# A change to a kernel

A Trainium2 kernel in Tile. Each change is traced through the code before it is run; then its result is given, and at the end why.

## The inputs

From the reference program:

~~~python
D_MODEL = 1024
BATCH = 1
SEQ = 1024
DEPTH = 1
HEAD_DIM = 64
N_HEADS = D_MODEL // HEAD_DIM
NSA_HEADS = N_HEADS // 2
SB_HEADS = N_HEADS - NSA_HEADS
NSA_KV_GROUPS = 2
NSA_REP = NSA_HEADS // NSA_KV_GROUPS
CMP_BLOCK = 32
CMP_STRIDE = 16
CMP_HIDDEN = 256
SEL_BLOCK = 64
SEL_TOP = 8
SEL_QBLK = 32
WINDOW = 512
QBLK = 128
N_BUCKETS = 32
MAX_DISTANCE = 128
D_FF = 2816
CONV_WIDTH = 3
EPS = 1e-6
NEG_INF = -1e30
FORCED_BONUS = 1e6
NSA_WIDTH = NSA_HEADS * HEAD_DIM
SB_WIDTH = SB_HEADS * HEAD_DIM
KV_WIDTH = NSA_KV_GROUPS * HEAD_DIM
GATE_WIDTH = NSA_HEADS * 3
IN_SPLIT_SIZES = (NSA_WIDTH, KV_WIDTH, KV_WIDTH, KV_WIDTH, KV_WIDTH, KV_WIDTH, KV_WIDTH,
                  GATE_WIDTH, SB_WIDTH, SB_WIDTH, SB_WIDTH)
IN_COLS = sum(IN_SPLIT_SIZES)
kernel_name = 'hybrid_nsa_stickbreaking_convffn'
_drawn_inputs = setup_inputs
def setup_inputs(seed: int = 0) -> dict:
    key = jax.random.key(seed)
    ks = jax.random.split(key, 24)
    f32 = jnp.float32
    L = DEPTH
    def normal(k, shape, scale):
        return jax.random.normal(k, shape, f32) * scale
    def gain(k, shape):
        return 1.0 + 0.02 * jax.random.normal(k, shape, f32)
    return {
        'x': normal(ks[0], (BATCH, SEQ, D_MODEL), 1.0),
        'norm1_w': gain(ks[1], (L, D_MODEL)),
        'w_in': normal(ks[2], (L, D_MODEL, IN_COLS), D_MODEL ** -0.5),
        'cmp_pos_k': normal(ks[3], (L, CMP_BLOCK, HEAD_DIM), 0.1),
        'cmp_pos_v': normal(ks[4], (L, CMP_BLOCK, HEAD_DIM), 0.1),
        'cmp_k_w1': normal(ks[5], (L, CMP_BLOCK * HEAD_DIM, CMP_HIDDEN), (CMP_BLOCK * HEAD_DIM) ** -0.5),
        'cmp_k_w2': normal(ks[6], (L, CMP_HIDDEN, HEAD_DIM), CMP_HIDDEN ** -0.5),
        'cmp_v_w1': normal(ks[7], (L, CMP_BLOCK * HEAD_DIM, CMP_HIDDEN), (CMP_BLOCK * HEAD_DIM) ** -0.5),
        'cmp_v_w2': normal(ks[8], (L, CMP_HIDDEN, HEAD_DIM), CMP_HIDDEN ** -0.5),
        'gate_b': normal(ks[9], (L, GATE_WIDTH), 0.01),
        'nsa_out_norm_w': gain(ks[10], (L, NSA_WIDTH)),
        'sb_out_norm_w': gain(ks[11], (L, SB_WIDTH)),
        'w_out': normal(ks[12], (L, D_MODEL, D_MODEL), D_MODEL ** -0.5),
        'norm2_w': gain(ks[13], (L, D_MODEL)),
        'w_up': normal(ks[14], (L, D_MODEL, 2 * D_FF), D_MODEL ** -0.5),
        'conv_w': normal(ks[15], (L, CONV_WIDTH, 2 * D_FF), CONV_WIDTH ** -0.5),
        'conv_b': normal(ks[16], (L, 2 * D_FF), 0.01),
        'w_down': normal(ks[17], (L, D_FF, D_MODEL), D_FF ** -0.5),
        'rel_bias': normal(ks[18], (N_BUCKETS, NSA_HEADS), 0.1),
        'final_norm_w': gain(ks[19], (D_MODEL,)),
    }
def setup_inputs(seed=0):
    import zlib
    import numpy as np
    out = dict(_drawn_inputs(seed))
    spreads = {}
    factors = {'cmp_pos_k': 3.007,
     'gate_b': 8.0,
     'nsa_out_norm_w': 5.094,
     'sb_out_norm_w': 5.092,
     'norm2_w': 4.769,
     'conv_b': 8.0,
     'final_norm_w': 2.848}
    for name, (base, spread) in spreads.items():
        noise = np.random.default_rng([zlib.crc32(name.encode()), seed]).standard_normal(out[name].shape)
        drawn = base * np.exp(spread * noise) if base else spread * noise
        out[name] = jnp.asarray(drawn.astype(out[name].dtype))
    for name, factor in factors.items():
        out[name] = (out[name] * factor).astype(out[name].dtype)
    return out
~~~

## The kernel

This version passes the check below. Parts that the changes do not touch are left out, as marked.

~~~python
import math
from contextlib import ExitStack
import numpy as np
import concourse.bass as bass
import concourse.tile as tile
from concourse import mybir
from concourse.masks import make_identity
F32 = mybir.dt.float32
F32R = mybir.dt.float32r
BF16 = mybir.dt.bfloat16
I32 = mybir.dt.int32
AF = mybir.ActivationFunctionType
ALU = mybir.AluOpType
AX = mybir.AxisListType
PSUM = bass.MemoryType.PSUM
DRAM = bass.MemoryType.DRAM
P = 128
T = 1024
DM = 1024
KT = DM // P
NB = T // P
HD = 64
G = 2
R = 4
NBKT = 32
MAXD = 128
NCMP = 63
FF = 2816
NF = FF // P
EPS = 1e-6
NEG = -1e30
# ... lines 32 to 38 stand in the diff
    nf = np.maximum(n, 1).astype(np.float32)
    lb = half + (np.log(nf / np.float32(half)) / np.float32(math.log(MAXD / half))
                 * np.float32(NBKT - half)).astype(np.int32)
    lb = np.minimum(lb, NBKT - 1)
# ... lines 43 to 53 stand in the diff
    def __init__(self, tc, a, ctx):
        self.tc, self.nc, self.a, self.ctx = tc, tc.nc, a, ctx
        self.n = 0
        self.turn = {}
        self.alias = {}
        self.pp = ctx.enter_context(tc.tile_pool(name="pp", bufs=2, space=PSUM))
        self.small = ctx.enter_context(tc.tile_pool(name="small", bufs=2))
        self.const = ctx.enter_context(tc.tile_pool(name="const", bufs=1))
        self.dram = ctx.enter_context(tc.tile_pool(name="dram", bufs=1, space=DRAM))
# ... lines 63 to 65 left out
    def pool(self, name, side="left"):
        return self.tc.tile_pool(name=name, bufs=1, side=side, reuse_waits="tile")
    BUFS = {"mm": 2, "z": 3, "tr": 2, "o": 1}
    def ps(self, tag):
        cyc = self.alias.get(tag)
        if cyc:
            self.turn[tag] = (self.turn.get(tag, -1) + 1) % len(cyc)
            tag = cyc[self.turn[tag]]
        return self.pp.tile([P, 512], F32, tag=tag, name=self.uid("ps_" + tag), bufs=self.BUFS[tag])
    def tl(self, pool, shape, tag, bufs=1, dt=F32):
        return pool.tile(shape, dt, tag=tag, name=self.uid(tag), bufs=bufs)
    def st(self, shape, tag, bufs=2, dt=F32):
        return self.tl(self.small, shape, tag, bufs, dt)
    def constants(self):
        nc, a, const = self.nc, self.a, self.const
        self.ident = const.tile([P, P], F32, name="ident")
        make_identity(nc, self.ident)
        self.identb = const.tile([P, P], BF16, name="identb")
        nc.vector.tensor_copy(self.identb, self.ident)
        self.ii = const.tile([P, HD], F32, name="ii")
        nc.vector.tensor_add(self.ii, self.ident[:, 0:HD], self.ident[:, HD:P])
        self.zero = const.tile([P, 1], F32, name="zero")
        nc.vector.memset(self.zero, 0.0)
        mk = const.tile([P, P], F32, name="sbmask_f")
        nc.vector.memset(mk, 0.0)
        nc.gpsimd.affine_select(mk, mk, pattern=[[-1, P]], compare_op=ALU.is_gt, fill=NEG, base=0,
                                channel_multiplier=1)
        self.sbmask = const.tile([P, P], BF16, name="sbmask")
# ... lines 94 to 118 stand in the diff
        y = self.st([P, 16], "ry", 4)[:, :n]
        t = self.st([P, 16], "rt", 4)[:, :n]
        nc.vector.tensor_scalar(v, ss, scale, EPS, op0=ALU.mult, op1=ALU.add)
        nc.vector.tensor_scalar(y.bitcast(I32), v.bitcast(I32), -0.5, 1597463007.0, op0=ALU.mult, op1=ALU.add)
        for _ in range(3):
            nc.vector.scalar_tensor_tensor(t, y, -0.5, v, op0=ALU.mult, op1=ALU.mult)
            nc.vector.tensor_mul(t, t, y)
            nc.vector.scalar_tensor_tensor(y, t, 1.5, y, op0=ALU.add, op1=ALU.mult)
        return y
    def evac_hl(self, hi, lo, src, scale=None):
        nc = self.nc
        if scale is None:
            nc.scalar.activation(hi, src, AF.Copy)
            nc.vector.tensor_sub(lo, src, f(hi))
        else:
            nc.scalar.activation(hi, src, AF.Copy, scale=scale)
            nc.vector.scalar_tensor_tensor(lo, src, scale, f(hi), op0=ALU.mult, op1=ALU.subtract)
    def split_w(self, raw, hi, lo):
        nc = self.nc
        nc.scalar.activation(hi, raw, AF.Copy)
        nc.gpsimd.tensor_sub(lo, raw, f(hi))
    def load_cols(self, pool, src, c0, bufs=2, rbufs=2, parts=1):
        out = []
        n = KT // parts
        for i in range(parts):
            raw = self.tl(pool, [P, n, P], "wr", rbufs)
            hi = self.tl(pool, [P, n, P], "wh", bufs, F32R)
            lo = self.tl(pool, [P, n, P], "wl", bufs, F32R)
            self.nc.sync.dma_start(raw, src.rearrange("(k p) c -> p k c", p=P)[:, i * n:(i + 1) * n, c0:c0 + P])
            self.split_w(raw, hi, lo)
            out += [(hi[:, k, :], lo[:, k, :]) for k in range(n)]
        return out
    def mm3(self, out, pairs, fill=None):
        for _ in self.mm3_steps(out, pairs):
            if fill is not None:
                next(fill, None)
    def mm3_steps(self, out, pairs):
        nc = self.nc
        last = len(pairs) - 1
        for i, (lh, ll, rh, rl) in enumerate(pairs):
            nc.tensor.matmul(out, lh, rh, start=(i == 0), stop=False)
            nc.tensor.matmul(out, lh, rl, start=False, stop=False)
            nc.tensor.matmul(out, ll, rh, start=False, stop=(i == last))
            yield
    def transpose_in(self, blocks, hi, lo, scales):
        for _ in self.transpose_steps(blocks, hi, lo, scales):
            pass
    def transpose_steps(self, blocks, hi, lo, scales):
        nc = self.nc
        for k in range(KT):
            pt = self.ps("tr")
            for j in range(4):
                nc.tensor.transpose(pt[:, j * P:(j + 1) * P], blocks[j][k], self.ident)
            self.evac_hl(hi(k), lo(k), pt.rearrange("p (j t) -> p j t", j=4), scales[:, k:k + 1])
            yield
    def proj_t(self, w, uh, ul, evac):
        for c in range(2):
            pm = self.ps("mm")
            s = slice(c * 512, c * 512 + 512)
            self.mm3(pm, [(w[k][0], w[k][1], uh[:, k, s], ul[:, k, s]) for k in range(KT)])
            evac(c, pm)
    def evac_q(self, places, pm):
        nc = self.nc
        for e in range(2):
            own, oth = slice(64 * e, 64 * e + 64), slice(64 - 64 * e, 128 - 64 * e)
            q = places[e]
            src = pm[own, :]
            if len(q.shape) == 3:
                src = src.rearrange("p (j t) -> p j t", j=q.shape[1])
            nc.scalar.activation(q[own], src, AF.Copy, scale=0.125)
            nc.vector.scalar_tensor_tensor(q[oth], src, 0.125, f(q[own]), op0=ALU.mult, op1=ALU.subtract)
    def evac_k(self, ka, kb, c, pm):
        nc = self.nc
        s = slice(c * 512, c * 512 + 512)
        for e in range(2):
            own, oth = slice(64 * e, 64 * e + 64), slice(64 - 64 * e, 128 - 64 * e)
            nc.scalar.activation(ka[e][own, s], pm[own, :], AF.Copy)
            nc.scalar.activation(ka[e][oth, s], pm[own, :], AF.Copy)
            nc.vector.tensor_sub(kb[e][own, s], pm[own, :], f(ka[e][own, s]))
            nc.vector.tensor_sub(kb[e][oth, s], pm[own, :], f(ka[e][own, s]))
    def head_norm(self, sq, o, out):
        for _ in self.head_norm_steps(sq, o, out):
            pass
    def head_norm_steps(self, sq, o, out):
        nc = self.nc
        n, m = o.shape[1], o.shape[2]
        nc.gpsimd.tensor_mul(sq, o, o)
        yield
        yield
        ss = self.st([P, 16], "hss", 2)
        nc.vector.tensor_reduce(ss[:, :n * m].rearrange("p (a b) -> p a b", a=n), sq, axis=AX.X, op=ALU.add)
        r = self.rstd(ss[:, :n * m], n * m, 1.0 / HD)
# ... lines 211 to 220 stand in the diff
                yield from self.mm3_steps(pm, [w[k] + (uh[:, k, s], ul[:, k, s]) for k in range(KT)])
                evac(c, pm)
# ... lines 223 to 231 stand in the diff
        for c in range(2):
            pt = self.ps("tr")
            for j in range(4):
                kb = 4 * c + j
                nc.tensor.transpose(pt[:, j * P:(j + 1) * P], vt[:, kb * P:(kb + 1) * P], self.ident)
            src = pt.rearrange("p (j h d) -> p j h d", j=4, h=2)
            for e in range(2):
                v = V[e][:, 4 * c:4 * c + 4, :]
                self.evac_hl(v[:, :, 0:HD], v[:, :, HD:P], src[:, :, e, :])
        ops += [V, ka, kb_, qs]
        yield
    def sb_attend(self, p, ops, work, mx):
        osb = self.tl(work, [P, NB, 2, HD], "osb")
        units = []
        for e in range(2):
            for m in range(NB // 2):
                nk = 2 * m + 2
                u = {"e": e, "m": m, "carry": [None, None], "o": None}
                bs = list(range(nk, 0, -4))
                for b1 in bs:
                    units.append((u, max(0, b1 - 4), b1, b1 == bs[0], b1 == bs[-1]))
        aux = []
        for i in range(len(units) + self.SB_LAG):
            gens = []
            if i < len(units):
                gens.append(self.sb_front(ops, work, units[i]))
            if i >= self.SB_LAG:
                gens.append(self.sb_back(ops, work, units[i - self.SB_LAG], osb, mx, p, aux))
            while gens:
                for gen in list(gens):
                    if next(gen, self) is self:
                        gens.remove(gen)
# ... lines 264 to 267 left out
        for gen in aux:
            yield from gen
    SB_LAG = 2
    def sb_front(self, ops, work, chunk):
        nc = self.nc
        u, b0, b1, _, _ = chunk
        V, ka, kb_, qs = ops
        e, m, carry = u["e"], u["m"], u["carry"]
        A = u[b1] = self.tl(work, [P, 2, 512], "A", 4)
        for j in range(2):
            qb = 2 * m + j
            be = min(b1, qb + 1)
            w = (be - b0) * P
            n = max(w, 256)
            lq = qs[e][:, qb * P:(qb + 1) * P]
            tt = self.tl(work, [P, 513], "tt", 4)
            z = self.ps("z")
            ks = slice(b0 * P, b0 * P + n)
            diag = be == qb + 1
            nc.tensor.matmul(z[:, :n], lq, ka[e][:, ks], start=True, stop=False)
            nc.tensor.matmul(z[:, :n], lq, kb_[e][:, ks], start=False, stop=not diag)
# ... lines 289 to 292 left out
            if carry[j] is None:
# ... lines 294 to 297 left out
            nc.vector.tensor_tensor_scan(rev, rev, rev, 1.0 if carry[j] is None else carry[j],
                                         op0=ALU.mult, op1=ALU.bypass)
            carry[j] = tt[:, 0:1]
            nc.gpsimd.tensor_mul(A[:, j, 0:w], A[:, j, 0:w], tt[:, 1:w + 1])
            if be < b1:
                nc.gpsimd.memset(A[:, j, w:w + P], 0.0)
            yield
    def sb_back(self, ops, work, chunk, osb, mx, p, aux):
        nc = self.nc
        u, b0, b1, first, last = chunk
        e, m = u["e"], u["m"]
        V = ops[0][e]
# ... lines 310 to 315 stand in the diff
                for j in range(2):
                    c0 = (k0 + kk - b0) * P
                    nc.tensor.transpose(pt[:, kk * 256 + j * P:kk * 256 + (j + 1) * P], A[:, j, c0:c0 + P], self.ident)
# ... lines 319 to 331 stand in the diff
        ot = self.tl(work, [P, 256], "ot", 2)
        self.nc.scalar.activation(ot, o[:, :256], AF.Copy)
        yield
        self.finish(ot, osb[:, 2 * m:2 * m + 2, e, :])
        yield
        if m == NB // 2 - 1:
            sq = self.tl(work, [P, 513], "tt", 4)[:, 0:512].rearrange("p (b h d) -> p b h d", h=1, d=HD)
            yield from self.head_norm_steps(
                sq, osb[:, :, e:e + 1, :],
                mx[:, :, p * P + HD * e:p * P + HD * e + HD].rearrange("p b (h d) -> p b h d", h=1))
    def finish(self, ot, out):
        nc = self.nc
        pt = self.ps("tr")
# ... lines 345 to 386 stand in the diff
        kvc = pool.tile([P, 2, G, HD], F32, name="kvc")
        nc.sync.dma_start(kvc, self.kvc_d)
        self.kca, self.kcb = (pool.tile([P, G, 256], F32R, name=n) for n in ("kca", "kcb"))
        self.vca = pool.tile([P, G, P], F32R, name="vca")
        nc.vector.memset(f(self.kca), 0.0)
        nc.vector.memset(f(self.kcb), 0.0)
        self.evac_hl(self.kca[:, :, 0:HD], self.kcb[:, :, 0:HD], kvc[:, 0])
        self.evac_hl(self.vca[:, :, 0:HD], self.vca[:, :, HD:P], kvc[:, 1])
        self.bnear = pool.tile([P, 8, 256], F32, name="bnear")
        nc.sync.dma_start(self.bnear, self.bnear_d)
        self.bcmp = pool.tile([P, 8, 120], F32, name="bcmp")
        nc.sync.dma_start(self.bcmp, self.bcmp_d)
        self.mwin = pool.tile([P, 384], F32, name="mwin")
        nc.vector.memset(self.mwin, 0.0)
        nc.gpsimd.affine_select(self.mwin[:, :P], self.mwin[:, :P], pattern=[[1, P]], compare_op=ALU.is_gt,
                                fill=NEG, base=0, channel_multiplier=-1)
        self.score = pool.tile([P, 4, 16], F32, name="score")
        nc.vector.memset(self.score, 0.0)
        for i in range(4):
            for hf in range(2):
                cur = 2 * (i + 4) + hf
                rows = slice(64 * hf, 64 * hf + 64)
                nc.vector.memset(self.score[rows, i, 0:1], 1e6)
                nc.vector.memset(self.score[rows, i, cur - 1:cur + 1], 1e6)
                if cur < 15:
                    nc.vector.memset(self.score[rows, i, cur + 1:16], NEG)
    def compress(self, cp, wp, uh, ul):
        nc, a = self.nc, self.a
        kvc = self.tl(cp, [P, 2, G, HD], "kvc")
        nc.vector.memset(kvc, 0.0)
        for kv, c0 in enumerate((C_KC, C_VC)):
            src = self.tl(cp, [P, T], "kct")
            w = self.load_cols(wp, a["w_in"], c0, bufs=3, rbufs=2, parts=2)
# ... lines 420 to 426 stand in the diff
            pos = self.tl(cp, [32, 2, HD], "pos")
            for i in range(2):
                nc.sync.dma_start(pos[:, i, :], a[f"cmp_pos_{name}"])
            w2 = self.tl(cp, [P, 2, 2, HD], "w2")
            for i in range(2):
                nc.sync.dma_start(w2[:, :, i, :], a[f"cmp_{name}_w2"].rearrange("(t p) d -> p t d", p=P))
            pt = self.ps("tr")
            nc.tensor.transpose(pt[:, :32], pos.rearrange("p i d -> p (i d)"), self.ident[:32, :32])
            post = self.tl(cp, [P, 32], "post")
            nc.vector.tensor_copy(post, pt[:, :32])
            w1 = a[f"cmp_{name}_w1"].rearrange("(a p) h -> p a h", p=P)
            ph = self.ps("mm")
            for hb in range(2):
                blk = self.tl(cp, [P, 8, G, NCMP], "blk", 2)
                for g in range(G):
                    rows = slice(64 * g, 64 * g + 64)
                    sv = src[rows, :]
                    for par in range(2):
                        off = 16 * hb + par
                        x = bass.AP(tensor=sv.tensor, offset=sv.offset + off, ap=[sv.ap[0], [2, 8], [16, NCMP]])
                        pv = post[rows, off:16 * hb + 16:2][:, :, None].to_broadcast([64, 8, NCMP])
                        nc.vector.tensor_add(blk[64 * par:64 * par + 64, :, g, :], x, pv)
                for i in range(8):
                    if i % 2 == 0:
                        w1t = self.tl(cp, [P, 2, 256], "w1", 3)
# ... lines 452 to 457 stand in the diff
            pt = self.ps("tr")
            for t in range(2):
                nc.tensor.transpose(pt[:, 126 * t:126 * t + 126], hid[:, t * P:(t + 1) * P], self.ident[:126, :126])
            ht = self.tl(cp, [P, 2, G, P], "ht")
            nc.gpsimd.memset(ht, 0.0)
            sv = pt[:, :252].rearrange("p (t g n) -> p t g n", t=2, g=G)
            for i in range(2):
                nc.vector.tensor_copy(ht[:, :, :, 64 * i:64 * i + NCMP], sv)
            pk = self.ps("mm")
# ... lines 467 to 481 left out
    def logits(self, work, g, hp, qb, kA, kB, first, masks, near, tag, width, res):
        nc = self.nc
        L = (qb + 1 - first) * P
        nlo = max(qb - 1, 0) * P
        far = nlo - first * P
# ... lines 487 to 494 left out
        for i in range(2):
# ... lines 496 to 499 left out
            for (p0, p1) in pieces:
                n = max(p1 - p0, 256)
                k0 = first * P + p0
                z = self.ps("z")
                nc.tensor.matmul(z[:, :n], lq, kA[:, k0:k0 + n], start=True, stop=False)
                nc.tensor.matmul(z[:, :n], lq, kB[:, k0:k0 + n], start=False, stop=True)
                self.ttr(lg[i][:, p0:p1], z[:, :p1 - p0], masks(k0, k0 + p1 - p0), prev, mx[:, i, slot:slot + 1])
# ... lines 507 to 509 left out
            if i == 0:
                zn = self.ps("z")
# ... lines 512 to 523 left out
    def softmax(self, lg, mx, L, gate):
        nc = self.nc
        s = self.st([P, 2], "s", 4)
        for i in range(2):
            nc.scalar.activation(lg[i][:, :L], lg[i][:, :L], AF.Exp, scale=-1.0, bias=mx[:, i, 3:4],
                                 accum_out=s[:, i:i + 1])
            yield
        r = self.st([P, 2], "r", 4)
        nc.vector.reciprocal(r, s)
        for i in range(2):
            nc.gpsimd.tensor_scalar(lg[i][:, :L], lg[i][:, :L], r[:, i:i + 1], gate[:, i:i + 1],
                                    op0=ALU.mult, op1=ALU.mult)
            yield
# ... lines 537 to 542 stand in the diff
            for i in range(n):
                for h in range(2):
                    nc.tensor.transpose(pt[:, i * 256 + h * P:i * 256 + (h + 1) * P],
                                        lg[h][:, (i0 + i) * P:(i0 + i + 1) * P], self.ident)
# ... lines 547 to 558 stand in the diff
        lc = self.tl(work, [P, R, HD], "lc", 2)
        for h2 in range(2):
            z = self.ps("z")
            for i in range(2):
                lq = self.qn[:, qb, g * R + 2 * h2 + i, :]
                zo = z[:, i * 256:(i + 1) * 256]
# ... lines 565 to 567 left out
            nc.vector.tensor_add(lc[:, 2 * h2:2 * h2 + 2, :],
                                 z.rearrange("p (i n) -> p i n", i=2)[:, :, 0:HD],
                                 self.bcmp[:, hh:hh + 2, 56 - 8 * qb:120 - 8 * qb])
            yield
        nm = self.st([P, R], "nmc", 2)
        nc.vector.tensor_reduce(nm, lc, axis=AX.X, op=ALU.max, negate=True)
        s = self.st([P, R], "sc", 2)
        for h in range(R):
            nc.scalar.activation(lc[:, h, :], lc[:, h, :], AF.Exp, bias=nm[:, h:h + 1], accum_out=s[:, h:h + 1])
        if qb == 0:
            nc.gpsimd.affine_select(lc, lc, pattern=[[0, R], [-16, HD]], compare_op=ALU.is_ge, fill=0.0,
                                    base=-31, channel_multiplier=1)
        r = self.st([P, R], "rc", 2)
# ... lines 581 to 584 left out
        if qb >= 4:
            isum = self.st([P, 65], "isum", 2)
            nc.vector.memset(isum[:, 0:1], 0.0)
            nc.vector.tensor_reduce(isum[:, 1:65], lc.rearrange("p h n -> p n h"), axis=AX.X, op=ALU.add)
            imp = self.st([P, 16], "imp", 2)
# ... lines 590 to 617 left out
        pt = self.ps("tr")
        for h in range(R):
            nc.tensor.transpose(pt[:, h * P:(h + 1) * P], f(pc[:, h, :]), self.ident)
        ph = self.tl(work, [P, 512], "pch", 2, F32R)
# ... lines 622 to 624 left out
    def sparse(self, work, mxs):
# ... lines 626 to 628 left out
        cmp_of, rows, acc = {}, {}, {}
        aux = []
        on = {}
        def drain(gen):
            for _ in gen:
                pass
        def front(job):
# ... lines 636 to 638 left out
            if br == "win":
                first = max(qb - 4, 0)
# ... lines 641 to 648 left out
        def middle(job):
            lg, mx, L, gate, _ = rows[job]
            yield from self.softmax(lg, mx, L, gate)
        def back(job):
            qb, g, hp, br = job
            lg, _, L, _, first = rows.pop(job)
            if br == "win":
                o = acc[(qb, g, hp)] = self.ps("o")
                ph = cmp_of[(qb, g)][3]
# ... lines 658 to 663 left out
        def rest(qb, g, hp, o):
# ... lines 665 to 672 left out
            if g == 1 and hp == 1:
                nrm = self.tl(self.nt, [P, 512], "nb", 2).rearrange("p (o h d) -> p o h d", o=1, d=HD)
# ... lines 675 to 710 left out
        for gen in aux:
# ... lines 712 to 718 left out
        for k0 in self.KORDER[::2]:
# ... lines 720 to 739 left out
    def out_first(self, work, mxs):
# ... lines 741 to 752 left out
        for tb in range(3):
# ... lines 754 to 756 left out
        for i, k in enumerate(self.KORDER):
            for tb in range(3):
                if i == 0:
                    pms[tb] = self.ps("z")
                self.out_product(pms[tb], w, tb, [k])
                yield
            next(load, None)
# ... lines 764 to 766 left out
        for tb in range(3):
            nc.vector.tensor_add(mxs[:, tb, :], pms[tb], mxs[:, tb, :])
        for tb in range(3, NB):
            pm = self.ps("z")
            for k in self.KORDER:
                self.out_product(pm, w, tb, [k])
                yield
            nc.vector.tensor_add(mxs[:, tb, :], pm, mxs[:, tb, :])
    MID, LAG = 1, 3
    def row_transpose(self, rows, out):
        nc = self.nc
        pt = self.ps("tr")
        for k in range(4):
            nc.tensor.transpose(pt[:, k * P:(k + 1) * P], rows[:, k * P:(k + 1) * P], self.ident)
        src = pt.rearrange("p (k t) -> p k t", k=4)
        self.evac_hl(out[:, 0:4, :], out[:, 4:8, :], src)
    def run(self):
        nc, a, tc, ctx = self.nc, self.a, self.tc, self.ctx
        self.constants()
        hr = ctx.enter_context(self.pool("hright", "right"))
        mxs = hr.tile([P, NB, 512], F32, name="mxs")
        st_u = ExitStack()
        up = st_u.enter_context(self.pool("up"))
        uh = up.tile([P, KT, T], F32R, name="uh")
# ... lines 791 to 819 stand in the diff
                        fill = self.sb_project(p + 1, wp, stk[1 - p % 2], vp, uh, ul, nxt)
                    else:
# ... lines 822 to 829 stand in the diff
            st_a.close()
            st_b.close()
        nq = ctx.enter_context(self.pool("nq", "right"))
        self.qn = nq.tile([P, NB, 8, P], F32R, name="qn")
        self.nt = ctx.enter_context(self.pool("nt", "right"))
        self.mts = nq.tile([P, NB, 8, P], F32R, name="mts")
# ... lines 836 to 838 left out
        nsap = st_attn.enter_context(self.pool("nsap", "right"))
        self.vs = nsap.tile([P, NB, G, P], F32R, name="vs")
        self.vw = nsap.tile([P, NB, G, P], F32R, name="vw")
        self.gates = nsap.tile([P, NB, 24], F32, name="gates")
        w_in = a["w_in"]
        with self.pool("wv") as wv:
            for src, ka, kb in ((C_KW, self.kwa, self.kwb), (C_KS, self.ksa, self.ksb)):
                self.proj_t(self.load_cols(wp, w_in, src, bufs=3, parts=2), uh, ul,
                            lambda c, pm, ka=ka, kb=kb: self.evac_k(ka, kb, c, pm))
            self.project_v(wv, uh, ul)
            for p in range(4):
                self.proj_t(self.load_cols(wp, w_in, C_QN + p * P, bufs=3, parts=2), uh, ul,
                            lambda c, pm, p=p: self.evac_q(
                                [self.qn[:, 4 * c:4 * c + 4, 2 * p + e, :] for e in range(2)], pm))
        st_u.close()
        self.alias = {"tr": ["tr", "tr", "mm"], "o": ["o", "mm"]}
        with self.pool("tabs") as tabs, self.pool("nw") as work, self.pool("lgs") as self.lgs:
            self.load_tables(tabs)
# ... lines 857 to 862 stand in the diff
        for i, sv in enumerate(src):
            nc.scalar.activation(junk, sv, AF.Square, accum_out=ss[:, i:i + 1])
        if len(src) == 2:
            nc.vector.tensor_add(ss[:, 0:1], ss[:, 0:1], ss[:, 1:2])
        return ss[:, 0:1]
    def normalise(self, src, dst):
        nc = self.nc
        r = self.rstd(self.square_sums(dst[0], src), 1, 1.0 / DM)
        for sv, dv in zip(src, dst):
            nc.vector.tensor_scalar(dv, sv, r[:, 0:1], None, op0=ALU.mult)
    def project_v(self, pool, uh, ul):
        nc, a = self.nc, self.a
        n = 2 * P + 24
        src = a["w_in"].rearrange("(k p) c -> p k c", p=P)
        hi, lo = [], []
        for i in range(2):
            h_ = pool.tile([P, 4, n], F32R, tag="wh", name=self.uid("wh"), bufs=2)
            l_ = pool.tile([P, 4, n], F32R, tag="wl", name=self.uid("wl"), bufs=2)
            for j in range(4):
# ... lines 882 to 886 left out
                hi.append(h_[:, j, :])
                lo.append(l_[:, j, :])
        gb = pool.tile([P, 24], F32, name="gb", bufs=1)
        nc.sync.dma_start(gb, a["gate_b"].rearrange("(o c) -> o c", o=1).to_broadcast([P, 24]))
        for tb in range(NB):
            pm = self.ps("mm")
            s = slice(tb * P, (tb + 1) * P)
            self.mm3(pm[:, :n], [(uh[:, k, s], ul[:, k, s], hi[k], lo[k]) for k in range(KT)])
# ... lines 895 to 899 left out
    def mlp(self, mxs):
# ... lines 901 to 907 left out
        blocks = []
# ... lines 909 to 915 left out
        fill = None
        with self.pool("wo") as wo:
# ... lines 918 to 924 left out
            for tb in range(NB):
                pm = self.ps("mm")
# ... lines 927 to 932 left out
                if tb == 3:
                    fill = self.transpose_steps(blocks, lambda k: half(k, 0, 0), lambda k: half(k, 0, 1), self.w_norm2)
                    blocks = []
# ... lines 936 to 940 left out
    def ffn(self, h, half, ffw, between):
        nc, a, tc = self.nc, self.a, self.tc
        with self.pool("ff") as ff, ExitStack() as st_fd:
# ... lines 944 to 947 left out
            rows = []
            def up(i):
# ... lines 950 to 956 left out
                for gv, c in order:
                    fill = None
                    if i == 0:
                        if (gv, c) == (1, 0):
                            fill = between
# ... lines 962 to 967 left out
                    pm = self.ps("mm")
# ... lines 969 to 998 left out
            def down(fs, tbs, last=False):
                for tb in tbs:
# ... lines 1001 to 1007 left out
                    if last:
                        y = self.tl(ffw, [P, KT, P], "wr", 2).rearrange("p k c -> p (k c)")
                        ss = self.square_sums(self.tl(self.nt, [P, 512], "na", 2), [h[i][:, tb, :] for i in range(2)])
# ... lines 1011 to 1013 left out
            def finish(tb, y, ss):
                r = self.rstd(ss, 1, 1.0 / DM)
                for i in range(2):
# ... lines 1017 to 1020 left out
                    else:
                        nc.vector.scalar_tensor_tensor(y[:, cs], h[i][:, tb, :], r[:, 0:1], fnw[:, cs],
                                                       op0=ALU.mult, op1=ALU.mult)
                nc.sync.dma_start(a["out"][tb * P:(tb + 1) * P, :], y)
            early, late = range(NB // 2), range(NB // 2, NB)
# ... lines 1026 to 1038 left out
            down(range(NF - 4, NF), range(6, NB), True)
            finish(*rows.pop(0))
_INS = ["x", "norm1_w", "w_in", "cmp_pos_k", "cmp_pos_v", "cmp_k_w1", "cmp_k_w2", "cmp_v_w1", "cmp_v_w2",
        "gate_b", "nsa_out_norm_w", "sb_out_norm_w", "w_out", "norm2_w", "w_up", "conv_w", "conv_b",
# ... lines 1043 to 1046 left out
        Kern(tc, aps, ctx).run()
def kernel(**inputs):
    import concourse.bacc as bacc
    from concourse.bass_utils import run_bass_kernel_spmd
    nc = bacc.Bacc("TRN2", target_bir_lowering=False, num_devices=1)
    arrays, aps = {}, {}
# ... lines 1053 to 1060 stand in the diff
    with tile.TileContext(nc) as tc:
        emit(tc, aps)
    r = run_bass_kernel_spmd(nc, [arrays], core_ids=[0])
    return r.results[0]["out_d"].reshape(1, T, DM)
~~~

## The check

Each version is built for the chip and then run in the instruction-level simulator with its race detector on. The run must end, and the outputs must be finite and agree with the reference within bounds. A version can fail by a data race, a semaphore race, a deadlock, NaN or inf, wrong values, a read of memory that it has not written, or a refusal by the build. The simulator fills memory that was never written with NaN and refuses most reads of bytes that still belong to an earlier tile. Tile gives a tile its slot at its first write; tiles of one tag take their slots in the order in which the code first writes them, while other ready work may be reordered; a deadlock over slots is found when the kernel is built.

## Change 1, to the kernel above

~~~diff
--- before.py
+++ after.py
@@ -32,7 +32,8 @@
 C_QN, C_KC, C_VC, C_KS, C_VS, C_KW, C_VW, C_G = 0, 512, 640, 768, 896, 1024, 1152, 1280
 C_QS, C_KSB, C_VSB = 1304, 1816, 2328
 NOH1 = 383
-M_LO, M_HI = -10, 7
+PACE = (0.85, 1.1)
+M_LO, M_HI = -9, 7
 def _bucket(dist):
     n = np.maximum(dist, 0)
     half = NBKT // 2
@@ -43,11 +44,7 @@
     return np.where(n < half, n, lb)
 def _shape_constants():
     b1 = _bucket(np.arange(NOH1) - 127)
-    oh1 = (b1[None, :] == np.arange(NBKT)[:, None]).astype(np.float32)
-    m = np.arange(M_LO, M_HI)
-    b2 = _bucket(np.arange(P)[None, :] - 16 * m[:, None] - 31)
-    oh2 = (b2[None] == np.arange(NBKT)[:, None, None]).astype(np.float32)
-    return oh1, np.ascontiguousarray(oh2.reshape(NBKT, -1))
+    return (b1[None, :] == np.arange(NBKT)[:, None]).astype(np.float32)
 def f(ap):
     return ap.bitcast(F32)
 class Kern:
@@ -94,25 +91,29 @@
         nc.vector.tensor_copy(self.sbmask, mk)
     def columns(self, stage):
         nc, a = self.nc, self.a
-        rows = stage.tile([44, 4, P], F32, name="cw_rows")
-        for i in range(3):
-            nc.sync.dma_start(rows[:, i, :], a["conv_w"][i].rearrange("(r p) -> r p", p=P))
-        nc.sync.dma_start(rows[:, 3, :], a["conv_b"].rearrange("(r p) -> r p", p=P))
-        nrm = stage.tile([8, 3, P], F32, name="nrm_rows")
+        nrm = self.tl(stage, [P, T], "KA", 2)[0:8, 0:3 * P].rearrange("q (i p) -> q i p", i=3)
         nc.sync.dma_start(nrm[:, 0, :], a["norm1_w"].rearrange("(r p) -> r p", p=P))
         nc.sync.dma_start(nrm[0:4, 1, :], a["nsa_out_norm_w"].rearrange("(r p) -> r p", p=P))
         nc.sync.dma_start(nrm[4:8, 1, :], a["sb_out_norm_w"].rearrange("(r p) -> r p", p=P))
         nc.sync.dma_start(nrm[:, 2, :], a["norm2_w"].rearrange("(r p) -> r p", p=P))
         pt = self.ps("tr")
         for i in range(3):
-            nc.tensor.transpose(pt[:, 176 + 8 * i:184 + 8 * i], nrm[:, i, :], self.ident[:8, :8])
-        for i in range(4):
-            nc.tensor.transpose(pt[:, 44 * i:44 * i + 44], rows[:, i, :], self.ident[:44, :44])
+            nc.tensor.transpose(pt[:, 8 * i:8 * i + 8], nrm[:, i, :], self.ident[:8, :8])
         self.cols = self.const.tile([P, 200], F32, name="cols")
-        nc.vector.tensor_copy(self.cols, pt[:, :200])
+        nc.vector.tensor_copy(self.cols[:, 176:200], pt[:, :24])
         self.w_norm1 = self.cols[:, 176:184]
         self.w_onorm = self.cols[:, 184:192]
         self.w_norm2 = self.cols[:, 192:200]
+        yield
+        rows = self.tl(stage, [P, T], "KB", 2)[0:44, 0:4 * P].rearrange("q (i p) -> q i p", i=4)
+        for i in range(3):
+            nc.sync.dma_start(rows[:, i, :], a["conv_w"][i].rearrange("(r p) -> r p", p=P))
+        nc.sync.dma_start(rows[:, 3, :], a["conv_b"].rearrange("(r p) -> r p", p=P))
+        yield
+        pt = self.ps("tr")
+        for i in range(4):
+            nc.tensor.transpose(pt[:, 44 * i:44 * i + 44], rows[:, i, :], self.ident[:44, :44])
+        nc.vector.tensor_copy(self.cols[:, :176], pt[:, :176])
     def rstd(self, ss, n, scale):
         nc = self.nc
         v = self.st([P, 16], "rv", 4)[:, :n]
@@ -211,10 +212,10 @@
         rv = r[:, :n * m].rearrange("p (a b) -> p a b", a=n)
         yield
         nc.gpsimd.tensor_mul(out, o, rv[:, :, :, None].to_broadcast([P, n, m, HD]))
-    def sb_project(self, p, wp, stk, vp, uh, ul, ops):
+    def sb_project(self, p, wp, stk, vp, uh, ul, ops, qpool=None):
         nc, a = self.nc, self.a
-        def steps(c0, evac):
-            w = self.load_cols(wp, a["w_in"], c0 + p * P, bufs=3, rbufs=2, parts=2)
+        def steps(c0, evac, pool=wp):
+            w = self.load_cols(pool, a["w_in"], c0 + p * P, bufs=3 if pool is wp else 2, rbufs=2, parts=2)
             for c in range(2):
                 pm = self.ps("mm")
                 s = slice(c * 512, c * 512 + 512)
@@ -223,9 +224,16 @@
                 yield
         ka = [self.tl(stk, [P, T], "KA", 2, F32R) for _ in range(2)]
         kb_ = [self.tl(stk, [P, T], "KB", 2, F32R) for _ in range(2)]
-        yield from steps(C_KSB, lambda c, pm: self.evac_k(ka, kb_, c, pm))
+        keys = steps(C_KSB, lambda c, pm: self.evac_k(ka, kb_, c, pm))
         qs = [self.tl(stk, [P, T], "QS", 2, F32R) for _ in range(2)]
-        yield from steps(C_QS, lambda c, pm: self.evac_q([q[:, c * 512:c * 512 + 512] for q in qs], pm))
+        queries = steps(C_QS, lambda c, pm: self.evac_q([q[:, c * 512:c * 512 + 512] for q in qs], pm), qpool or wp)
+        if qpool:
+            for gen in (keys, queries):
+                for _ in range(KT + 1):
+                    next(gen)
+                    yield
+        yield from keys
+        yield from queries
         vt = self.tl(vp, [P, T], "vt")
         yield from steps(C_VSB, lambda c, pm: nc.scalar.activation(vt[:, c * 512:c * 512 + 512], pm, AF.Copy))
         V = [self.tl(vp, [P, NB, P], "V", 3, F32R) for _ in range(2)]
@@ -310,6 +318,14 @@
         if first:
             u["o"] = self.ps("o")
         o, A = u["o"], u[b1]
+        def product(k0, ph, pl):
+            for kk in range(2):
+                kb = k0 + kk
+                s = slice(kk * 256, kk * 256 + 256)
+                nc.tensor.matmul(o[:, :256], V[:, kb, :], ph[:, s], start=(first and k0 == b1 - 2 and kk == 0),
+                                 stop=False)
+                nc.tensor.matmul(o[:, :256], V[:, kb, :], pl[:, s], start=False, stop=(kb == 1))
+        ready = None
         for k0 in range(b1 - 2, b0 - 1, -2):
             pt = self.ps("tr")
             for kk in range(2):
@@ -319,13 +335,14 @@
             ph = self.tl(work, [P, 512], "ph", 3, F32R)
             pl = self.tl(work, [P, 512], "pl", 3, F32R)
             self.evac_hl(ph, pl, pt)
-            for kk in range(2):
-                kb = k0 + kk
-                s = slice(kk * 256, kk * 256 + 256)
-                nc.tensor.matmul(o[:, :256], V[:, kb, :], ph[:, s], start=(first and k0 == b1 - 2 and kk == 0),
-                                 stop=False)
-                nc.tensor.matmul(o[:, :256], V[:, kb, :], pl[:, s], start=False, stop=(kb == 1))
-            yield
+            yield
+            if ready:
+                product(*ready)
+                yield
+            ready = (k0, ph, pl)
+        yield
+        product(*ready)
+        yield
         if last:
             aux.append(self.sb_rest(work, o, osb, mx, p, e, m))
     def sb_rest(self, work, o, osb, mx, p, e, m):
@@ -345,42 +362,36 @@
         for j in range(2):
             nc.tensor.matmul(pt[:, j * HD:(j + 1) * HD], ot[:, j * P:(j + 1) * P], self.ii, start=True, stop=True)
         nc.vector.tensor_copy(out, pt[:, :2 * HD].rearrange("p (j d) -> p j d", j=2))
-    def bias_tables(self, tmp):
+    def bias_tables(self, stage):
         nc, a = self.nc, self.a
-        rb = tmp.tile([NBKT, 8], F32, name="rb")
-        r31 = tmp.tile([NBKT, 8], F32, name="r31")
-        oh1 = tmp.tile([NBKT, NOH1], F32, name="oh1")
-        oh2 = tmp.tile([NBKT, (M_HI - M_LO) * P], F32, name="oh2")
+        t = self.tl(stage, [P, T], "QS", 2)
+        rb, r31, oh1, g = t[:NBKT, 0:8], t[:NBKT, 8:16], t[:NBKT, 16:16 + NOH1], t[:8, 512:512 + NOH1]
         nc.sync.dma_start(rb, a["rel_bias"])
         nc.sync.dma_start(r31, a["rel_bias"][NBKT - 1:NBKT, :].to_broadcast([NBKT, 8]))
         nc.sync.dma_start(oh1, a["oh1"])
-        nc.sync.dma_start(oh2, a["oh2"])
-        nc.vector.tensor_sub(rb, rb, r31)
-        pg = self.ps("tr")
+        nc.gpsimd.tensor_sub(rb, rb, r31)
+        pg = self.ps("z")
         nc.tensor.matmul(pg[:8, :NOH1], rb, oh1, start=True, stop=True)
-        g = tmp.tile([8, NOH1], F32, name="g")
-        nc.vector.tensor_copy(g, pg[:8, :NOH1])
-        nc.vector.memset(g[:, :127], NEG)
+        nc.gpsimd.memset(g[:, :127], NEG)
+        nc.scalar.activation(g[:, 127:], pg[:8, 127:NOH1], AF.Copy)
         gd = self.dram.tile([8, NOH1], F32, name="gd")
         nc.sync.dma_start(gd, g)
-        brev = tmp.tile([P, 8, 256], F32, name="brev")
-        nc.sync.dma_start(brev, bass.AP(tensor=gd.tensor, offset=gd.offset, ap=[[1, P], [NOH1, 8], [1, 256]]))
-        bnear = tmp.tile([P, 8, 256], F32, name="bnear0")
-        nc.vector.tensor_copy(bnear, brev[:, :, ::-1])
+        brev = [self.tl(stage, [P, T], tag, 2).rearrange("p (h j) -> p h j", h=4) for tag in ("KA", "KB")]
+        for i in range(2):
+            nc.sync.dma_start(brev[i], bass.AP(tensor=gd.tensor, offset=gd.offset + 4 * i * NOH1,
+                                                 ap=[[1, P], [NOH1, 4], [1, 256]]))
+        yield
         self.bnear_d = self.dram.tile([P, 8, 256], F32, name="bnear_d")
-        nc.sync.dma_start(self.bnear_d, bnear)
-        pb = self.ps("tr")
-        nm = M_HI - M_LO
-        for i in range(nm):
-            nc.tensor.matmul(pb[:, 8 * i:8 * i + 8], oh2[:, i * P:(i + 1) * P], rb, start=True, stop=True)
-        bcmp = tmp.tile([P, 8, 120], F32, name="bcmp0")
-        nc.vector.memset(bcmp, 0.0)
-        nc.vector.memset(bcmp[:, :, 56 + M_HI:], NEG)
-        v = bcmp[:, :, 56 + M_LO:56 + M_HI]
-        nc.vector.tensor_copy(v, pb[:, :8 * nm].rearrange("p (m h) -> p h m", h=8))
-        nc.gpsimd.affine_select(v, v, pattern=[[0, 8], [-16, nm]], compare_op=ALU.is_ge, fill=NEG,
-                                base=-16 * M_LO - 31, channel_multiplier=1)
         self.bcmp_d = self.dram.tile([P, 8, 120], F32, name="bcmp_d")
+        bcmp = self.tl(stage, [P, T], "KB", 2)[:, :960].rearrange("p (h m) -> p h m", h=8)
+        nc.gpsimd.memset(bcmp, 0.0)
+        nc.gpsimd.memset(bcmp[:, :, 56 + M_HI:], NEG)
+        for i, tag in enumerate(("QS", "KA")):
+            hs = slice(4 * i, 4 * i + 4)
+            bnear = self.tl(stage, [P, T], tag, 2).rearrange("p (h j) -> p h j", h=4)
+            nc.vector.tensor_copy(bnear, brev[i][:, :, ::-1])
+            nc.sync.dma_start(self.bnear_d[:, hs, :], bnear)
+            nc.gpsimd.tensor_copy(bcmp[:, hs, 56 + M_LO:56 + M_HI], brev[i][:, :, 240::-16])
         nc.sync.dma_start(self.bcmp_d, bcmp)
     def load_tables(self, pool):
         nc = self.nc
@@ -420,7 +431,7 @@
             for c in range(2):
                 pm = self.ps("mm")
                 s = slice(c * 512, c * 512 + 512)
-                self.mm3(pm, [w[k] + (uh[:, k, s], ul[:, k, s]) for k in range(KT)])
+                yield from self.mm3_steps(pm, [w[k] + (uh[:, k, s], ul[:, k, s]) for k in range(KT)])
                 nc.scalar.activation(src[:, s], pm, AF.Copy)
                 yield
             name = "kv"[kv]
@@ -452,6 +463,7 @@
                         nc.sync.dma_start(w1t, w1[:, 8 * hb + i:8 * hb + i + 2, :])
                     nc.tensor.matmul(ph[:126, :256], blk[:, i].rearrange("p g n -> p (g n)"), w1t[:, i % 2, :],
                                      start=(hb == 0 and i == 0), stop=(hb == 1 and i == 7))
+                    yield
                 yield
             hid = self.tl(cp, [126, 256], "hid")
             nc.scalar.activation(hid, ph[:126, :256], AF.Gelu_apprx_tanh)
@@ -537,6 +549,13 @@
     def pv(self, work, o, lg, L, V, first, last):
         nc = self.nc
         nk = L // P
+        def product(i0, n, ph, pl):
+            for i in range(n):
+                s = slice(i * 256, i * 256 + 256)
+                nc.tensor.matmul(o[:, :256], V[:, first + i0 + i, :], ph[:, s], start=False, stop=False)
+                nc.tensor.matmul(o[:, :256], V[:, first + i0 + i, :], pl[:, s], start=False,
+                                 stop=(last and i0 + i == nk - 1))
+        ready = None
         for i0 in range(0, nk, 2):
             n = min(2, nk - i0)
             pt = self.ps("tr")
@@ -547,12 +566,13 @@
             ph = self.tl(work, [P, 512], "ph", 3, F32R)
             pl = self.tl(work, [P, 512], "pl", 3, F32R)
             self.evac_hl(ph[:, :n * 256], pl[:, :n * 256], pt[:, :n * 256])
-            for i in range(n):
-                s = slice(i * 256, i * 256 + 256)
-                nc.tensor.matmul(o[:, :256], V[:, first + i0 + i, :], ph[:, s], start=False, stop=False)
-                nc.tensor.matmul(o[:, :256], V[:, first + i0 + i, :], pl[:, s], start=False,
-                                 stop=(last and i0 + i == nk - 1))
-            yield
+            yield
+            if ready:
+                product(*ready)
+            ready = (i0, n, ph, pl)
+        yield
+        product(*ready)
+        yield
     def compressed(self, work, g, qb, res):
         nc = self.nc
         gates = self.gates[:, qb, :].rearrange("p (g r b) -> p g r b", g=G, r=R)[:, g]
@@ -791,29 +811,16 @@
         ul = up.tile([P, KT, T], F32R, name="ul")
         wp = st_u.enter_context(self.pool("wp"))
         with self.pool("sbv", "right") as vp:
-            with self.pool("xin") as xin, self.pool("xtab", "right") as xtab:
-                self.columns(xtab)
-                blocks = []
-                for tb in range(NB):
-                    xt = self.tl(xin, [P, DM], "x", 4)
-                    nc.sync.dma_start(xt, a["x"][tb * P:(tb + 1) * P, :])
-                    un = self.tl(xin, [P, DM], "un", 4)
-                    self.normalise([xt], [un])
-                    blocks.append([un[:, k * P:(k + 1) * P] for k in range(KT)])
-                    if tb % 4 == 3:
-                        s = slice((tb - 3) * P, (tb + 1) * P)
-                        self.transpose_in(blocks, lambda k: uh[:, k, s].rearrange("p (j t) -> p j t", j=4),
-                                          lambda k: ul[:, k, s].rearrange("p (j t) -> p j t", j=4), self.w_norm1)
-                        blocks = []
             st_b, st_a = ExitStack(), ExitStack()
             stk = [None, st_b.enter_context(self.pool("stkb", "right"))]
-            with self.pool("btab") as btab:
-                self.bias_tables(btab)
             stk[0] = st_a.enter_context(self.pool("stka", "right"))
+            ops = []
+            with self.pool("xin") as xin:
+                proj = self.sb_project(0, wp, stk[0], vp, uh, ul, ops, xin)
+                self.load_norm(xin, vp, mxs, uh, ul, proj, stk[1])
+                for _ in proj:
+                    pass
             with self.pool("sbw") as work:
-                ops = []
-                for _ in self.sb_project(0, wp, stk[0], vp, uh, ul, ops):
-                    pass
                 for p in range(4):
                     nxt = []
                     if p < 3:
@@ -822,8 +829,12 @@
                         st_a.close()
                         cp = st_a.enter_context(self.pool("cmp", "right"))
                         fill = self.compress(cp, wp, uh, ul)
+                    due = 0.0
                     for _ in self.sb_attend(p, ops, work, mxs):
-                        next(fill, None)
+                        due += PACE[p == 3]
+                        while due >= 1.0:
+                            due -= 1.0
+                            next(fill, None)
                     for _ in fill:
                         pass
                     ops = nxt
@@ -857,6 +868,49 @@
             self.sparse(work, mxs)
         st_attn.close()
         self.mlp(mxs)
+    def load_norm(self, xin, vp, mxs, uh, ul, proj, stage):
+        nc, a = self.nc, self.a
+        xs = [mxs[:, 2 * tb:2 * tb + 2, :].rearrange("p a b -> p (a b)") for tb in range(NB // 2)]
+        xs += [self.tl(xin, [P, DM], "x", 4) for tb in range(NB // 2)]
+        for tb in range(NB // 2):
+            nc.sync.dma_start(xs[tb], a["x"][tb * P:(tb + 1) * P, :])
+        columns = self.columns(stage)
+        next(columns)
+        next(proj)
+        for tb in range(NB // 2, NB):
+            nc.sync.dma_start(xs[tb], a["x"][tb * P:(tb + 1) * P, :])
+        def rows(tbs):
+            n = len(tbs)
+            ss = self.st([P, 4], "ss4", 3)
+            for i, tb in enumerate(tbs):
+                junk = self.tl(vp, [P, T], "vt")
+                nc.scalar.activation(junk, xs[tb], AF.Square, accum_out=ss[:, i:i + 1])
+            r = self.rstd(ss[:, :n], n, 1.0 / DM)
+            for i, tb in enumerate(tbs):
+                nc.vector.tensor_scalar(xs[tb], xs[tb], r[:, i:i + 1], None, op0=ALU.mult)
+        def transposes(c):
+            s = slice(c * 512, c * 512 + 512)
+            return self.transpose_steps([[xs[4 * c + j][:, k * P:(k + 1) * P] for k in range(KT)] for j in range(4)],
+                                        lambda k: uh[:, k, s].rearrange("p (j t) -> p j t", j=4),
+                                        lambda k: ul[:, k, s].rearrange("p (j t) -> p j t", j=4), self.w_norm1)
+        rows([0, 1])
+        rows([2, 3])
+        for k, _ in enumerate(transposes(0)):
+            if k == 2:
+                rows([4, 5, 6, 7])
+            if k > 1:
+                next(proj)
+        tables = self.bias_tables(stage)
+        next(tables)
+        next(columns)
+        for _ in range(2):
+            next(proj)
+        for _ in transposes(1):
+            next(proj)
+        for _ in range(KT):
+            next(proj)
+        next(columns, None)
+        next(tables, None)
     def square_sums(self, junk, src):
         nc = self.nc
         ss = self.st([P, 2], "ss", 4)
@@ -1053,8 +1107,7 @@
     for name in _INS:
         v = np.asarray(inputs[name])
         arrays[name + "_d"] = np.ascontiguousarray(v if name in _WHOLE else v[0])
-    oh1, oh2 = _shape_constants()
-    arrays["oh1_d"], arrays["oh2_d"] = oh1, oh2
+    arrays["oh1_d"] = _shape_constants()
     for name, v in arrays.items():
         aps[name[:-2]] = nc.dram_tensor(name, v.shape, mybir.dt.from_np(v.dtype), kind="ExternalInput").ap()
     aps["out"] = nc.dram_tensor("out_d", (T, DM), F32, kind="ExternalOutput").ap()
~~~

### Trace

1. Hunks in order.
   - Constants: `PACE` is added and `M_LO` goes from -10 to -9.
   - `_shape_constants` loses `oh2`, and `kernel()` loses `oh2_d`.
   - `columns` becomes a generator. It stages in tags "KA" and "KB" of `stage`, uses "tr" banks, and writes `self.cols` in two parts.
   - `sb_project` gains `qpool`, with interleaved `keys` and `queries` over "mm" banks.
   - `sb_back` and `pv` delay their products by one pair, touching tags "ph" and "pl" and bank "o".
   - `bias_tables` becomes a generator over tags "QS", "KA" and "KB", one "z" bank and two DRAM tables.
   - `compress` yields more often.
   - `run` drops `xtab` and `btab`, and paces `fill` by `due`.
   - `load_norm` is new: it touches `mxs`, pool `xin`, tag "vt", `uh`, `ul` and `proj`.

2. Table indices. The gather gives `brev[p,h,j] = gd[h, p+j]`, and `oh1` column x stands for distance x-127. The compressed table needs distance p-16m-31, so j = 96-16m. For m=-9 that is 240, for m=0 it is 96, and for m=6 it is 0. `240::-16` gives 240 down to 0, which is 16 values, and `56 + M_LO:56 + M_HI` is 47:63, also 16. For m=-10 the distance is p+129, at least 129, so the bucket is 31 and the difference from `r31` is 0, which is what `nc.gpsimd.memset(bcmp, 0.0)` supplies. Negative distances hit `g[:, :127]`, set to NEG. The table closes.

3. Legality in `bias_tables`. `pg` is PSUM and is read by `nc.scalar.activation(g[:, 127:], pg[:8, 127:NOH1], AF.Copy)`, which ScalarE may do. The GpSimd instructions touch `rb`, `r31`, `g`, `bcmp` and `brev`, all SBUF, so the Trainium skill's PSUM page, which bars GpSimd from PSUM, is respected. `g` spans columns 512 to 895 of a 1024-column tile and does not meet `oh1` (16 to 399).

4. Slots in `stkb`. In the order of the calls, "KA" is first written by `nrm`, then `brev[0]`, then the second `bnear`. "KB" is first written by `brev[1]` in `next(tables)`, then `rows` in the second `next(columns)`, then `bcmp`. Could `bcmp` wait on `brev[1]`, which is still read after the memset of `bcmp`? The scheduler takes a slot from a free pool, and `rows` is last read by the transposes of `next(columns, None)`, which stands before `next(tables, None)`. So the slot of `rows` frees without needing `bcmp`. The third "KA" tile takes the slot of `nrm`, read only in the first part of `columns`. "QS" has two tiles for two slots. No cycle is visible here.

5. `columns` in parts. The first `next` writes `self.cols[:, 176:200]` from `pt[:, :24]`, before `transposes(0)` reads `self.w_norm1`. The third fills `self.cols[:, :176]`. Both parts are written before use.

6. The `sb_project` generator. `proj` is created with `qpool=xin`. Its first `next` allocates `ka`, `kb_` and `qs`, makes two generators without running them, enters `for gen in (keys, queries)` and executes `next(gen)` before its own `yield`. That enters `steps`: `w = self.load_cols(...)`, then c=0, `pm = self.ps("mm")`, and `yield from self.mm3_steps(...)`. `load_cols` is an ordinary function and holds no yield. Could a hidden line yield between the load and the products? Old lines 211 to 220 are in one hunk, lines 221 and 222 are the printed `yield from` and `evac(c, pm)`, and line 223 is the `yield` heading the next hunk. The numbering leaves no room for one.

7. So what does the first `next(proj)` emit? In `mm3_steps`, i=0 issues three matmuls and only then yields. The operands are `w[0]`, `uh[:, 0, 0:512]` and `ul[:, 0, 0:512]`.

8. Who has written `uh[:, 0, 0:512]` by then? In `load_norm` the order is four DMAs into `mxs`, `next(columns)`, `next(proj)`, four more DMAs, `rows([0, 1])`, `rows([2, 3])`, then `transposes(0)`. The writes to `uh` and `ul` come from `evac_hl(hi(k), lo(k), ...)` inside `transpose_steps`, which first runs in that last loop. In `run`, `uh` and `ul` are fresh tiles of pool `up`; the old `transpose_in` that filled them before any projection is removed. `columns` does not touch them. No write precedes this read.

9. Could dependency tracking put the matmul after the later evacuation? Dependencies follow the traced accesses: a read traced first followed by a write is a write-after-read, which holds the evacuation behind the matmul. Reordering of ready work cannot reverse that. A tile also gets its slot at its first write, and here the read comes before any write.

10. The count of trips, to exclude a misread. For c=0, `steps` makes 8 product yields and one after `evac`, 9 in all, which equals `KT + 1`. `load_norm` gives 1 early call, then k=2 to 7 (6 calls), then 2: 9 calls. At k=2 the call is the second and uses `uh[:, 1, :]`, already written; at k=7 it uses index 6; the two after it do index 7 and the evacuation. Only the first call is out of place, and it alone reads index 0, columns 0 to 511. `transposes(1)` then drives `queries` c=0 over columns 0 to 511, which are complete. Afterwards `for _ in range(KT)` gives the query evacuation and seven products of `keys` c=1, after the second half is written.

11. Remaining places. `junk` uses tag "vt" of one slot, is written before its release, and precedes the real `vt`. In `sb_back`, a four-block chunk has k0=b1-2 then b1-4: the first pair is stored, the second iteration computes the first, and the tail computes the second. A two-block chunk passes straight to the tail, so `ready` is never None. The start condition still matches the first product, and `kb == 1` the last. In `pv`, L=128 gives one pair with n=1, and the tail keeps its stop flag. At most two "ph" tiles of one generator are live against three slots. `for _ in fill` exhausts whatever pacing leaves over.

12. Weighing. The index work, slot order and delayed products close. The early `next(proj)` is certain on every schedule: three matmuls, the first group of the key projection, read `uh[:, 0, 0:512]` and `ul[:, 0, 0:512]` before any instruction has written them. The forecast is a refusal as a read of memory never written. If the read were let through, NaN would come through the same matmul, as the second possibility.

Verdict before the run: it reads memory that it has not written, or goes out of bounds (chance of passing: 4 in 100).

### Result

The version read memory that it had not written, or went out of bounds.

~~~text
RuntimeError: Attempt to read data for sbuf tensor uh_91 (id: 13) accessed memory that's uninitialized
~~~

## Trying a fix

Steps 6 to 8 of the trace found it: the first `next(proj)` reads `uh[:, 0, 0:512]`, in the tile that the message names `uh_91`. The repair has to end that call after `load_cols`; a `yield` in `steps` keeps the early weight load, and `KT + 2` counts it.

~~~diff
--- before.py
+++ after.py
@@ -217,4 +217,5 @@
         def steps(c0, evac, pool=wp):
             w = self.load_cols(pool, a["w_in"], c0 + p * P, bufs=3 if pool is wp else 2, rbufs=2, parts=2)
+            yield
             for c in range(2):
                 pm = self.ps("mm")
@@ -230,5 +231,5 @@
         if qpool:
             for gen in (keys, queries):
-                for _ in range(KT + 1):
+                for _ in range(KT + 2):
                     next(gen)
                     yield
~~~

The first call now only loads. At k=2 to 7 the calls issue products 0 to 5, and two more issue 6 and 7. `transposes(1)` drives the key evacuation, the query load and six query products, all on columns 0 to 511. Keys c=1 starts after that loop, and at most two "mm" banks are open. The remaining risk is a later fault in the paced fill, which the early stop hid. Chance of passing: 86 in 100.

The patched version passed the check.

The run confirms that ending the early call after `load_cols` removes the read; the patched version was not run on a chip. It is a cure, with no order added beyond it: each product now follows its operand's write. The early weight load stays, but the first key evacuation moves into the first step of `transposes(1)`, and the query load moves from that step to the second. Dropping the early `next(proj)` would also mend it, giving up the prefetch. `KT + 2` without the new `yield` would leave the first read where it was.

## Why change 1 failed

The rule comes from the check: bytes that nothing has written may not be read by a matmul such as this one. Program order makes a write traced later wait behind the read, so it cannot rescue it.

The kernel before the change had the same unbroken `load_cols` and matmuls, but ran `transpose_in` over all blocks before any `sb_project`.

A chip would be harmed too (not run): the code multiplies leftover SBUF bytes into the first key projection.

The trace in hindsight. The forecast was right. Steps 6 to 8 decided it: no yield between load and product, and no writer of `uh` before the first `next(proj)`. The count of 1 + 6 + 2 = 9 calls and the claim that only the first is misplaced both recount correctly.

Step 3 is false in small numbers: "columns 512 to 895" ends at 894, and `oh1` "(16 to 399)" ends at 398; nothing depended on it. Step 1 counts two DRAM tables in `bias_tables`; with `gd` it writes three DRAM tiles, and nothing depended on that either.

Step 4 leaned on the builder's free pool for the third "KB" tile. That doubt was settled when the failing version was built, since a deadlock over slots is found then; the new table and the delayed products are settled not by the failing run but by the patched version, which keeps those lines and passed.

To carry over. When a generator is primed early to prefetch, follow its first `next` through every nested generator to the first `yield`, and check that each operand read on the way has already been written.
